# A change to a kernel

A Trainium2 kernel in Tile. Each change is traced through the code before it is run; then its result is given, and at the end why.

## The inputs

From the reference program:

~~~python
D_MODEL = 1024
BATCH = 1
SEQ = 256
DEPTH = 1
HEAD_DIM = 64
MIX_WIDTH = D_MODEL
ATT_HEADS = 8
GDN_HEADS = 8
ATT_WIDTH = ATT_HEADS * HEAD_DIM
GDN_WIDTH = GDN_HEADS * HEAD_DIM
MOBA_BLOCK = 256
MOBA_TOPK = 3
MOBA_QCHUNK = 32
GDN_CHUNK = 64
CONV_WIDTH = 4
D_FF = 4 * D_MODEL
REL_BUCKETS = 32
REL_MAX_EXACT = 16
REL_MAX_DIST = 128
EPS = 1e-6
IN_SIZES = [ATT_WIDTH, ATT_WIDTH, ATT_WIDTH, 3 * GDN_WIDTH, GDN_WIDTH, GDN_HEADS, GDN_HEADS]
IN_COLS = sum(IN_SIZES)
CONV_WIDTH_2 = D_MODEL
CONV_K = 3
RET_HEADS = 4
RET_QK_DIM = D_MODEL // RET_HEADS
RET_V_DIM = 2 * RET_QK_DIM
RET_QK = RET_HEADS * RET_QK_DIM
RET_V = RET_HEADS * RET_V_DIM
CHUNK = 128
ROPE_BASE = 10000.0
D_FF_2 = -(-8 * D_MODEL // (3 * 256)) * 256
IN_SIZES_2 = (CONV_WIDTH_2, CONV_WIDTH_2, CONV_WIDTH_2, RET_QK, RET_QK, RET_V, RET_V, D_MODEL, D_MODEL)
N_IN = sum(IN_SIZES_2)
_drawn_inputs = setup_inputs
def setup_inputs(seed=0):
    out = dict(first_inputs(seed))
    for name, value in second_inputs(seed + 1).items():
        if name != "x":
            out[name + "_2"] = value
    return out
def setup_inputs(seed=0):
    import zlib
    import numpy as np
    out = dict(_drawn_inputs(seed))
    spreads = {}
    factors = {'g_ret_2': 6.306, 'g_ffn_2': 3.732}
    for name, (base, spread) in spreads.items():
        noise = np.random.default_rng([zlib.crc32(name.encode()), seed]).standard_normal(out[name].shape)
        drawn = base * np.exp(spread * noise) if base else spread * noise
        out[name] = __import__('jax').numpy.asarray(drawn.astype(out[name].dtype))
    for name, factor in factors.items():
        out[name] = (out[name] * factor).astype(out[name].dtype)
    return out
~~~

## The kernel

This version passes the check below.

~~~python
import math
from contextlib import ExitStack, contextmanager
import numpy as np
import concourse.bass as bass
import concourse.tile as tile
from concourse import mybir
from concourse._compat import with_exitstack
from concourse.masks import make_identity
F32 = mybir.dt.float32
F32R = mybir.dt.float32r
AF = mybir.ActivationFunctionType
ALU = mybir.AluOpType
AX = mybir.AxisListType
PSUM = bass.MemoryType.PSUM
S = 256
D = 1024
NH = 8
EPS = 1e-6
NEG = -1e30
FF1 = 4096
FF2 = 2816
GATE_H = ("sq", "sq", "xh", None, "ln")
GATE_L = ("xs", "xs", "xl", None, "g")
TAIL = 4
GMAJ = (0, 1)
FILL = (10, 2, 0.6, 1.3)
BANKS = {"mm": 3, "sd": 3, "at": 2}
SLOTS = {"t": 24, "g": 22, "j": 2, "n": 4, "h": 5, "k": 8}
def shape_constants():
    p = np.arange(128)
    i, c = p % 64, p // 64
    j = np.arange(64)
    f32 = np.float32
    items = {}
    freqs = f32(10000.0) ** (-np.arange(0, 256, 2, dtype=f32) / f32(256))
    ang = np.arange(S, dtype=f32)[None, :] * freqs[:, None].astype(f32)
    items["cos"] = np.cos(ang)
    items["sin"] = np.sin(ang)
    items["tri"] = i[:, None] <= j[None, :]
    items["ones_bd"] = c[:, None] == c[None, :]
    items["ntri"] = -1.0 * ((c[:, None] == c[None, :]) & (p[:, None] <= p[None, :]))
    items["aft"] = (c[:, None] == c[None, :]) & (p[:, None] > p[None, :])
    for s in (16, 32):
        items[f"lev{s}"] = (
            (i[:, None] // (2 * s) == j[None, :] // (2 * s))
            & (i[:, None] % (2 * s) >= s)
            & (j[None, :] % (2 * s) < s)
        )
    items["eye16"] = np.tile((np.arange(16)[:, None] == np.arange(16)[None, :]).reshape(1, 256), (128, 1))
    n = np.arange(S)
    m = np.arange(2)[None, :, None] * 128 + p[:, None, None]
    items["dpos"] = np.maximum(n[None, None, :] - m, 0).reshape(128, -1)
    items["dneg"] = np.maximum(m - n[None, None, :], 0).reshape(128, -1)
    items["rmask"] = (i[:, None] // 16) == np.arange(4)[None, :]
    items["chunk"] = c[:, None] == np.arange(2)[None, :]
    d = np.arange(256)
    big = 16 + (np.log(np.maximum(d, 1).astype(f32) / f32(16)) / f32(math.log(8.0)) * f32(16)).astype(np.int32)
    bucket = np.where(d < 16, d, np.minimum(big, 31))
    hot = np.zeros((128, 256))
    hot[:32] = np.arange(32)[:, None] == bucket[None, :]
    items["hot"] = hot
    order = ("tri", "ones_bd", "ntri", "aft", "chunk", "rmask", "lev16", "lev32", "eye16", "hot",
             "cos", "sin", "dpos", "dneg")
    offs, cols, o = {}, [], 0
    for k in order:
        v = items[k]
        w = v.shape[1]
        if o % 512 + w > 512 or k == "cos":
            cols.append(np.zeros((128, -o % 512), f32))
            o += -o % 512
        offs[k] = (o, w)
        cols.append(v.astype(f32))
        o += w
    return np.ascontiguousarray(np.concatenate(cols, axis=1)), offs
CONST, COFF = shape_constants()
NMIX = COFF["cos"][0] // 512
@with_exitstack
def body(ctx: ExitStack, tc: tile.TileContext, I: dict, cst: bass.AP, out: bass.AP, dbg=None):
    nc = tc.nc
    P = 128
    def dump(name, ap):
        if dbg is not None:
            dbg(name, ap)
    const = ctx.enter_context(tc.tile_pool(name="const", bufs=1))
    wpool = ctx.enter_context(tc.tile_pool(name="wpool", bufs=1))
    xpool = ctx.enter_context(tc.tile_pool(name="xpool", bufs=1))
    small = ctx.enter_context(tc.tile_pool(name="small", bufs=3))
    psum = ctx.enter_context(tc.tile_pool(name="psum", bufs=1, space=PSUM))
    dram = ctx.enter_context(tc.tile_pool(name="dram", bufs=1, space=bass.MemoryType.DRAM))
    uid = [0]
    def nm(s):
        uid[0] += 1
        return f"{s}_{uid[0]}"
    def T2(name, dt=F32, shape=None, tag="t"):
        return xpool.tile(shape or [P, 512], dt, tag=tag, name=nm(name), bufs=SLOTS[tag])
    def G2(name, dt=F32, shape=None):
        return T2(name, dt, shape, "g")
    def T1(name, tag="h"):
        return xpool.tile([P, 256], F32, tag=tag, name=nm(name), bufs=SLOTS[tag])
    def sm(name, n):
        return small.tile([P, n], F32, tag=f"{name}{n}", name=nm(name))
    def bank(tag):
        return psum.tile([P, 512], F32, tag=tag, name=nm(tag), bufs=BANKS[tag])
    def mmps():
        return bank("mm")
    def sdps():
        return bank("sd")
    def atps():
        return bank("at")
    def act(o, i, f, **kw):
        nc.scalar.activation(o, i, f, **kw)
    def tt(o, a, b, op, eng=None):
        (eng or nc.vector).tensor_tensor(o, a, b, op=op)
    def stt(o, a, s, b, op0, op1):
        nc.vector.scalar_tensor_tensor(o, a, s, b, op0=op0, op1=op1)
    MUL, ADD, SUB, MAX = ALU.mult, ALU.add, ALU.subtract, ALU.max
    x = xpool.tile([P, 2, D], F32, tag="x", name="x")
    xin = I["x"][0].rearrange("(t p) d -> p t d", p=P)
    for t in range(2):
        for gs in (slice(0, 512), slice(512, D)):
            nc.sync.dma_start(x[:, t, gs], xin[:, t, gs])
    last, started = {}, []
    @contextmanager
    def after(what):
        if what in last:
            with tc.issue_after(last[what].ins):
                yield
        else:
            yield
    def row_bcast(name, eng=None):
        a = I[name]
        h = [xpool.tile([P, 512], F32, tag="wb", name=nm("wb"), bufs=4) for _ in range(2)]
        with after("pow"):
            for i in range(2):
                (eng or nc.gpsimd).dma_start(h[i], bass.AP(tensor=a.tensor, offset=a.offset + i * 512,
                                                           ap=[[0, P], [1, 512]]))
        return h
    wb_pre = row_bcast("pre_mix_norm", nc.scalar)
    ident = const.tile([P, P], F32, name="ident")
    make_identity(nc, ident)
    neghalf = const.tile([P, 32], F32, name="neghalf")
    nc.gpsimd.memset(neghalf, -0.5)
    ones = const.tile([P, P], F32, name="ones")
    nc.gpsimd.memset(ones, 1.0)
    zero = const.tile([P, 256], F32, name="zero")
    nc.gpsimd.memset(zero, 0.0)
    act(zero[:, 0:1], zero[:, 0:1], AF.Square)
    CT = {}
    def load_consts(first, n):
        for i in range(first, first + n):
            CT[i] = T2("cs")
            with after("pow"):
                nc.gpsimd.dma_start(CT[i], cst[:, i * 512:(i + 1) * 512])
    def C(name):
        o, w = COFF[name]
        return CT[o // 512][:, o % 512:o % 512 + w]
    def load_w(w, k0, nk, c0, ncol):
        raw = wpool.tile([P, nk, ncol], F32, tag="raw", name=nm("raw"), bufs=3)
        nc.sync.dma_start(raw, w[k0 * P:(k0 + nk) * P, c0:c0 + ncol].rearrange("(k p) n -> p k n", p=P))
        H = wpool.tile([P, nk, ncol], F32R, tag="wh", name=nm("wh"), bufs=6)
        L = wpool.tile([P, nk, ncol], F32R, tag="wl", name=nm("wl"), bufs=6)
        n = len(started)
        started.append(1)
        with after(GATE_H[n] if n < len(GATE_H) else None):
            act(H, raw, AF.Copy)
        with after(GATE_L[n] if n < len(GATE_L) else None):
            tt(L, raw, H.bitcast(F32), SUB)
        return H, L
    def mm(o, a, b, start=True, stop=True):
        nc.tensor.matmul(o, a, b, start=start, stop=stop)
    def mm3(o, lh, ll, rh, rl, start, stop):
        mm(o, lh, rh, start, False)
        mm(o, lh, rl, False, False)
        mm(o, ll, rh, False, stop)
    class Chan:
        def __init__(self, n, name, tags="tt"):
            self.h, self.l = [], []
            self.grow(n, name, tags)
        def grow(self, n, name, tags):
            self.h += [T2(name + "h", F32R, [P, 2, S], tags[0]) for _ in range(n // 2)]
            self.l += [T2(name + "l", F32R, [P, 2, S], tags[1]) for _ in range(n // 2)]
        def at(self, k, t=None):
            s = slice(0, S) if t is None else slice(t * P, (t + 1) * P)
            return self.h[k // 2][:, k % 2, s], self.l[k // 2][:, k % 2, s]
    def gemm_tok_steps(w, c0, X, evac):
        ps = [mmps() for _ in range(2)]
        for q in range(4):
            H, L = load_w(w, 2 * q, 2, c0, 512)
            for t in range(2):
                for k in range(2):
                    kk = 2 * q + k
                    mm3(ps[t], *X.at(kk, t), H[:, k, :], L[:, k, :], kk == 0, kk == 7)
            if q == 3:
                for t in range(2):
                    evac(t, ps[t])
            yield 2.6
    def gemm_ch_steps(w, c0, X, evac):
        ps = mmps()
        for f in range(2):
            H, L = load_w(w, 0, 8, c0 + f * P, P)
            o = ps[:, f * 256:(f + 1) * 256]
            for k in range(8):
                XH, XL = X.at(k)
                mm(o, H[:, k, :], XH, k == 0, False)
                mm(o, H[:, k, :], XL, False, False)
                mm(o, L[:, k, :], XH, False, k == 7)
            if f == 1:
                evac(ps)
            yield 2.6
    def gemm_tok(*a):
        for _ in gemm_tok_steps(*a):
            pass
    def gemm_ch(*a):
        for _ in gemm_ch_steps(*a):
            pass
    class GemmK:
        def __init__(self, w, nk):
            self.w, self.nk, self.k, self.ps, self.held = w, nk, 0, None, {}
        def load(self, kk):
            if self.ps is None:
                self.ps = [[mmps(), mmps()], [mmps(), atps()]]
            if kk not in self.held:
                self.held[kk] = load_w(self.w, kk, 1, 0, D)
            return self.held[kk]
        def use(self, X, kk, t, g):
            H, L = self.load(kk)
            gs = slice(g * 512, (g + 1) * 512)
            mm3(self.ps[t][g], *X.at(kk, t), H[:, 0, gs], L[:, 0, gs], kk == 0, kk == self.nk - 1)
        def step(self, X):
            for t in range(2):
                for g in range(2):
                    self.use(X, self.k, t, g)
            self.k += 1
        def finish(self, X, tail=((0, TAIL), (1, TAIL))):
            while self.k < self.nk - sum(c for t, c in tail if t == 0):
                self.step(X)
            at = [self.k, self.k]
            for n, (t, c) in enumerate(tail):
                ks = range(at[t], at[t] + c)
                at[t] += c
                if at[t] == self.nk and t in GMAJ:
                    for kk in ks:
                        self.load(kk)
                    for g in range(2):
                        for kk in ks:
                            self.use(X, kk, t, g)
                else:
                    for kk in ks:
                        for g in range(2):
                            self.use(X, kk, t, g)
            return self.ps
    def gemm_k(w, nk, X, *a):
        return GemmK(w, nk).finish(X, *a)
    def gemm_head(groups, X):
        ps = [[None] * 2 for _ in groups]
        def use(gr, q, t, H, L):
            if q == 0:
                ps[gr][t] = atps() if (gr, t) == (0, 1) else mmps()
            for k in range(2):
                kk = 2 * q + k
                mm3(ps[gr][t], *X.at(kk, t), H[:, k, :], L[:, k, :], kk == 0, kk == 7)
            if q == 3:
                groups[gr][2](t, ps[gr][t])
        chunks = [(gr, q) for gr in range(2) for q in range(4)]
        for part in (chunks[:6], chunks[6:]):
            W = [load_w(groups[gr][0], 2 * q, 2, groups[gr][1], 512) for gr, q in part]
            for t in range(2):
                for (gr, q), hl in zip(part, W):
                    use(gr, q, t, *hl)
    def rstd(o, ss, n, dim):
        ms = sm("ms", n)
        nc.vector.tensor_scalar(ms, ss, 1.0 / dim, EPS, op0=MUL, op1=ADD)
        tt(o, ms, neghalf[:, :n], ALU.pow, nc.gpsimd)
    def split_T(ps, X, k0, t, scale=None):
        for j in range(2):
            v = ps[:, j * 256:(j + 1) * 256].rearrange("p (k n) -> p k n", k=2)
            hv = X.h[k0 // 2 + j][:, :, t * P:(t + 1) * P]
            lv = X.l[k0 // 2 + j][:, :, t * P:(t + 1) * P]
            if scale is None:
                last["xh"] = nc.scalar.activation(hv, v, AF.Copy)
                last["xl"] = nc.vector.tensor_tensor(lv, v, hv.bitcast(F32), op=SUB)
            else:
                act(hv, v, AF.Copy, scale=scale)
                stt(lv, v, scale, hv.bitcast(F32), MUL, SUB)
    GS = [slice(0, 512), slice(512, D)]
    def rms_of(srcs):
        ss = sm("ss", 2)
        for i in range(2):
            last["sq"] = nc.scalar.activation(T2("junk", tag="j"), srcs[i], AF.Square, scale=1.0 / 32, accum_out=ss[:, i:i + 1])
        ms, r = sm("ms", 1), sm("r", 1)
        stt(ms, ss[:, 0:1], EPS, ss[:, 1:2], ADD, ADD)
        last["pow"] = nc.gpsimd.tensor_tensor(r, ms, neghalf[:, :1], op=ALU.pow)
        return r
    def rms_row(xt, wb):
        r = rms_of([xt[:, gs] for gs in GS])
        xs = [T2("xs", tag="n") for _ in range(2)]
        for i in range(2):
            tt(xs[i], xt[:, GS[i]], wb[i], MUL)
        for i in range(2):
            last["xs"] = nc.vector.tensor_scalar(xs[i], xs[i], r, None, op0=MUL)
        return xs
    def rms_T(xt, wb, X, t):
        for i, xs in enumerate(rms_row(xt, wb)):
            ps = atps() if i else sdps()
            for k in range(4):
                nc.tensor.transpose(ps[:, k * P:(k + 1) * P], xs[:, k * P:(k + 1) * P], ident)
            split_T(ps, X, 4 * i, t)
    def post_norm_add(ps, wb, xt):
        r = rms_of(ps)
        tmp = [T2("pw", tag="n") for _ in range(2)]
        for i in range(2):
            tt(tmp[i], ps[i], wb[i], MUL)
        for i in range(2):
            stt(xt[:, GS[i]], tmp[i], r, xt[:, GS[i]], MUL, ADD)
    X = Chan(8, "xT")
    for t in range(2):
        rms_T(x[:, t, :], wb_pre, X, t)
    load_consts(0, 1)
    rows = const.tile([P, P], F32, name="rows")
    nc.gpsimd.memset(rows, 0.0)
    gnw_ = I["gdn_norm_w"]
    with after("pow"):
        nc.gpsimd.dma_start(rows[0:48, :], I["conv_w"][0].rearrange("j (f p) -> (j f) p", p=P))
        nc.gpsimd.dma_start(rows[48:72, :], I["w_conv_2"][0].rearrange("j (f p) -> (j f) p", p=P))
        nc.gpsimd.dma_start(rows[72:88, :], I["g_ret_2"][0].rearrange("(f p) -> f p", p=P))
        nc.gpsimd.dma_start(rows[88:89, :], bass.AP(tensor=gnw_.tensor, offset=gnw_.offset, ap=[[0, 2], [1, 64]]))
    chan = const.tile([P, P], F32, name="chan")
    tap1 = lambda j, f: chan[:, j * 12 + f:j * 12 + f + 1]
    tap2 = lambda j, f: chan[:, 48 + j * 8 + f:49 + j * 8 + f]
    gret = lambda f: chan[:, 72 + f:73 + f]
    gnw = chan[:, 88:89]
    def head_scalars(names):
        h = const.tile([P, 8 * 2 if names[0] == "A_log" else 8], F32, name=nm("hs"))
        w = h.shape[1] // 2
        with after("pow"):
            for i, n in enumerate(names):
                a = I[n]
                nc.gpsimd.dma_start(h[:, i * w:(i + 1) * w], bass.AP(tensor=a.tensor, offset=a.offset, ap=[[0, P], [1, w]]))
        return h
    hs = head_scalars(("A_log", "dt_bias"))
    load_consts(1, NMIX - 1)
    def log1p_exp_neg_abs(src, n):
        a, u, w, l, d, rw = (sm("lp" + c, n) for c in "auwldr")
        act(a, src, AF.Abs)
        act(u, a, AF.Exp, scale=-1.0)
        nc.vector.tensor_scalar(w, u, 1.0, None, op0=ADD)
        last["ln"] = nc.scalar.activation(l, w, AF.Ln)
        stt(d, w, -1.0, u, ADD, SUB)
        nc.vector.reciprocal(rw, w)
        tt(d, d, rw, MUL)
        tt(l, l, d, SUB)
        return l
    w_in = I["w_in"][0]
    def h8(ap):
        return ap.rearrange("p (h d) -> p h d", h=8)
    def a4(ap):
        return ap.rearrange("p (a n) -> p a n", a=4)
    def hb(ap):
        return ap[:, :, None].to_broadcast([P, 8, 64])
    def cb(name):
        return C(name)[:, None, :].to_broadcast([P, 8, 64])
    def pe(ap, e):
        return ap.rearrange("p (a e d) -> p a e d", a=4, e=2)[:, :, e, :]
    Y, Z, V = [None] * 6, [None] * 2, [None] * 2
    QT, KT = [None] * 2, [None] * 2
    BIAS, LG, PT = {}, {}, {}
    mix = Chan(0, "mix")
    def qkv(i):
        def conv_evac(ps):
            acc = T2("acc", tag="j")
            y = T2("y", tag="n")
            for j in range(2):
                f = 2 * i + j
                xp = ps[:, j * S:(j + 1) * S]
                a = acc[:, j * S:(j + 1) * S]
                act(a, xp, AF.Copy, scale=tap1(3, f))
                for tap, sh in ((2, 1), (1, 2), (0, 3)):
                    stt(a[:, sh:], xp[:, :S - sh], tap1(tap, f), a[:, sh:], MUL, ADD)
            act(y, acc, AF.Silu)
            Y[i] = y.rearrange("p (j n) -> p j n", j=2)
            dump(f"y{i}", y)
        yield from gemm_ch_steps(w_in, 1536 + 256 * i, X, conv_evac)
    def att_in(i):
        def qk_evac(ps):
            s_ = T2("aqk")
            act(s_, ps, AF.Copy)
            (QT if i < 2 else KT)[i % 2] = s_.rearrange("p (a n) -> p a n", a=2)
        yield from gemm_ch_steps(w_in, 256 * i, X, qk_evac)
    def z_in():
        def z_evac(t, ps):
            Z[t] = T2("z")
            act(Z[t], ps, AF.Silu)
        yield from gemm_tok_steps(w_in, 3072, X, z_evac)
    def v_in():
        def v_evac(t, ps):
            V[t] = T2("av")
            act(V[t], ps, AF.Copy)
        yield from gemm_tok_steps(w_in, 1024, X, v_evac)
    vd = dram.tile([8, 512], F32, name="vd")
    def bias_in():
        relT = const.tile([32, 8], F32, name="relT")
        with after("pow"):
            nc.gpsimd.dma_start(relT, I["rel_bias"].rearrange("h b -> b h"))
        vps = sdps()
        mm(vps[:8, :256], relT, C("hot")[:32, :])
        vec = T2("vec", tag="j")
        nc.gpsimd.memset(vec, NEG)
        nc.vector.tensor_copy(vec[:8, 127:383], vps[:8, :256])
        nc.gpsimd.dma_start(vd, vec[:8, :])
    def bias_tile(a, e):
        v = vd[:, :]
        b = T2("bias")
        nc.gpsimd.dma_start(b, bass.AP(tensor=v.tensor, offset=v.offset + (4 * a + e) * 512,
                                       ap=[[1, P], [1024, 2], [1, 256]]))
        BIAS[a, e] = b.rearrange("p (a k) -> p a k", a=2)[:, :, ::-1]
    def logits(a, e):
        er = slice(e * 64, (e + 1) * 64)
        pl0, pl1 = atps(), atps()
        for j in range(2):
            q_, k_ = QT[a][er, j, :], KT[a][er, j, :]
            mm(pl0[:, j * P:(j + 1) * P], q_[:, 0:P], k_[:, 0:P])
            mm(pl1[:, j * S:(j + 1) * S], q_[:, P:S], k_)
        bs = BIAS[a, e]
        lg0, lg1 = T1("lg0", "k"), T2("lg1")
        l0 = lg0.rearrange("p (j k) -> p j k", j=2)
        l1 = lg1.rearrange("p (j k) -> p j k", j=2)
        stt(l0, pl0[:, 0:S].rearrange("p (j k) -> p j k", j=2), 0.125, bs[:, :, P:S], MUL, ADD)
        stt(l1, pl1.rearrange("p (j k) -> p j k", j=2), 0.125, bs, MUL, ADD)
        nm_, sm_, rs_ = sm("nmx", 4), sm("sme", 4), sm("rse", 4)
        nc.vector.tensor_reduce(nm_[:, 0:2], l0, axis=AX.X, op=MAX, negate=True)
        nc.vector.tensor_reduce(nm_[:, 2:4], l1, axis=AX.X, op=MAX, negate=True)
        for j in range(2):
            act(l0[:, j, :], l0[:, j, :], AF.Exp, bias=nm_[:, j:j + 1], accum_out=sm_[:, j:j + 1])
            act(l1[:, j, :], l1[:, j, :], AF.Exp, bias=nm_[:, 2 + j:3 + j], accum_out=sm_[:, 2 + j:3 + j])
        nc.vector.reciprocal(rs_, sm_)
        for j in range(2):
            nc.vector.tensor_scalar(l0[:, j, :], l0[:, j, :], rs_[:, j:j + 1], None, op0=MUL)
            nc.vector.tensor_scalar(l1[:, j, :], l1[:, j, :], rs_[:, 2 + j:3 + j], None, op0=MUL)
        LG[a, e] = l0, l1
        yield 1.3
    def probs_T(a, e):
        l0, l1 = LG[a, e]
        pt0, pt1 = T2("pt0"), T1("pt1", "k")
        pp, pp1 = atps(), atps()
        for j in range(2):
            nc.tensor.transpose(pp[:, j * S:j * S + P], l0[:, j, :], ident)
            nc.tensor.transpose(pp[:, j * S + P:(j + 1) * S], l1[:, j, 0:P], ident)
            nc.tensor.transpose(pp1[:, j * P:(j + 1) * P], l1[:, j, P:S], ident)
        act(pt0, pp, AF.Copy)
        act(pt1, pp1[:, 0:S], AF.Copy)
        PT[a, e] = pt0.rearrange("p (j n) -> p j n", j=2), pt1.rearrange("p (j n) -> p j n", j=2)
        yield 0.7
    def att_out(a):
        mix.grow(2, "mix", "tt")
        po = atps()
        for j in range(2):
            for e in range(2):
                er = slice(e * 64, (e + 1) * 64)
                h = 2 * (2 * a + j) + e
                hc = slice(h * 64, (h + 1) * 64)
                mm(po[er, j * S:(j + 1) * S], V[0][:, hc], PT[a, e][0][:, j, :], True, False)
                mm(po[er, j * S + P:(j + 1) * S], V[1][:, hc], PT[a, e][1][:, j, :], False, True)
        act(mix.h[a], po.rearrange("p (j n) -> p j n", j=2), AF.Copy)
        tt(mix.l[a], po.rearrange("p (j n) -> p j n", j=2), mix.h[a].bitcast(F32), SUB)
        dump(f"oatt{a}", mix.h[a].bitcast(F32).rearrange("p j n -> p (j n)"))
        yield 2.0
    def fill():
        yield from qkv(2)
        yield from qkv(3)
        yield "k"
        yield from qkv(0)
        bias_in()
        yield from qkv(1)
        yield "q"
        yield from qkv(4)
        yield from qkv(5)
        yield "v"
        bias_tile(0, 0)
        yield from att_in(0)
        yield from att_in(2)
        yield from logits(0, 0)
        bias_tile(0, 1)
        yield from att_in(1)
        yield from logits(0, 1)
        bias_tile(1, 0)
        yield from z_in()
        yield "z"
        yield from probs_T(0, 0)
        yield from att_in(3)
        yield from logits(1, 0)
        bias_tile(1, 1)
        yield from probs_T(0, 1)
        yield from v_in()
        yield from logits(1, 1)
        yield from att_out(0)
        yield from probs_T(1, 0)
        yield from w_out_steps(2)
        yield from probs_T(1, 1)
        yield from att_out(1)
    side, passed = fill(), set()
    def go(what):
        while what not in passed if isinstance(what, str) else what > 0:
            c = next(side, None)
            if c is None:
                return
            if isinstance(c, str):
                passed.add(c)
            elif not isinstance(what, str):
                what -= c
    wout = GemmK(I["w_out"][0], 8)
    def w_out_steps(upto):
        while wout.k < upto:
            wout.step(mix)
            yield 2.6
    H, L = load_w(w_in, 0, 8, 3584, 16)
    pab = sdps()
    for k in range(8):
        XH, XL = X.at(k)
        mm(pab[:16, :S], H[:, k, :], XH, k == 0, False)
        mm(pab[:16, :S], H[:, k, :], XL, False, False)
        last["pab"] = nc.tensor.matmul(pab[:16, :S], L[:, k, :], XH, start=False, stop=k == 7)
    abT = T1("abT")
    last["ab"] = nc.vector.tensor_copy(abT[:16, :S], pab[:16, :S])
    go(0.1)
    with after("pab"):
        pc = sdps()
        nc.tensor.transpose(pc[:, :P], rows, ident)
    nc.vector.tensor_copy(chan, pc[:, :P])
    pab2 = sdps()
    for t in range(2):
        nc.tensor.transpose(pab2[:, t * 16:(t + 1) * 16], abT[:16, t * P:(t + 1) * P], ident[:16, :16])
    ab = sm("ab", 32)
    nc.vector.tensor_copy(ab, pab2[:, :32])
    ab = ab.rearrange("p (t c) -> p t c", t=2)
    nA = sm("nA", 8)
    with after("xh"):
        act(nA, hs[:, 0:8], AF.Exp)
    xa = sm("xa", 16)
    tt(xa.rearrange("p (t h) -> p t h", t=2), ab[:, :, 0:8], hs[:, None, 8:16].to_broadcast([P, 2, 8]), ADD)
    beta = sm("beta", 16)
    act(beta.rearrange("p (t h) -> p t h", t=2), ab[:, :, 8:16], AF.Exp, scale=-1.0)
    nc.vector.tensor_scalar(beta, beta, 1.0, None, op0=ADD)
    nc.vector.reciprocal(beta, beta)
    sp = log1p_exp_neg_abs(xa, 16)
    stt(sp, xa, 0.0, sp, MAX, ADD)
    g = sm("g", 16)
    last["g"] = nc.vector.scalar_tensor_tensor(
        g.rearrange("p (t h) -> p t h", t=2), sp.rearrange("p (t h) -> p t h", t=2), -1.0,
        nA[:, None, :].to_broadcast([P, 2, 8]), op0=MUL, op1=MUL)
    dump("g", g)
    dump("beta", beta)
    go(4)
    def tile_h(ap, t):
        return ap[:, t * 8:(t + 1) * 8]
    R1 = [G2("R1") for _ in range(2)]
    for t in range(2):
        tt(h8(R1[t]), hb(tile_h(g, t)), cb("tri"), MUL)
    gm = sm("gm", 32)
    tt(gm.rearrange("p (t c h) -> p t c h", t=2, c=2),
       g.rearrange("p (t h) -> p t h", t=2)[:, :, None, :].to_broadcast([P, 2, 2, 8]),
       C("chunk")[:, None, :, None].to_broadcast([P, 2, 2, 8]), MUL)
    EU, EB, EA = [], [], []
    for t in range(2):
        px = sdps()
        mm(px, C("ones_bd"), R1[t], True, False)
        mm(h8(px), C("ntri"), hb(tile_h(g, t)), False, True)
        ea = G2("ea")
        act(ea, px, AF.Abs)
        EA.append(ea)
    pg = sdps()
    mm(pg[:, 0:16], C("ntri"), g)
    mm(pg[:, 16:32], C("aft"), g)
    mm(pg[:, 32:64], ones, gm)
    for t in range(2):
        ee = G2("ee")
        act(ee, EA[t], AF.Exp, scale=-1.0)
        eb = G2("eb")
        tt(h8(eb), h8(ee), hb(tile_h(beta, t)), MUL, nc.gpsimd)
        eu = G2("eu")
        tt(h8(eu), h8(ee), cb("tri"), MUL, nc.gpsimd)
        EU.append(eu)
        EB.append(eb)
        dump(f"eu{t}", eu)
    EC, ER, GL, FB = sm("ec", 16), sm("er", 16), sm("gl", 32), sm("fb", 16)
    act(EC, pg[:, 0:16], AF.Exp, scale=-1.0)
    act(ER, pg[:, 16:32], AF.Exp)
    act(GL, pg[:, 32:64], AF.Exp)
    tt(FB, beta, EC, MUL)
    go(4)
    def tok_major(i0, t):
        ps = sdps()
        for f in range(4):
            nc.tensor.transpose(ps[:, f * P:(f + 1) * P], Y[i0 + f // 2][:, f % 2, t * P:(t + 1) * P], ident)
        return ps
    def inv_norm(p_, name):
        sq = G2("sq")
        act(sq, p_, AF.Square)
        ss = sm("ss" + name, 8)
        nc.vector.tensor_reduce(ss, h8(sq), axis=AX.X, op=ADD)
        r = sm("rn" + name, 8)
        rstd(r, ss, 8, 1.0)
        return r
    def turned(src):
        ps = sdps()
        for a in range(4):
            nc.tensor.transpose(ps[:, a * P:(a + 1) * P], src[:, a * P:(a + 1) * P], ident)
        return ps
    def pair_products(kt, rt, out, scale):
        ga = sdps(), sdps()
        for c in range(2):
            cr = slice(c * 64, (c + 1) * 64)
            for a in range(4):
                for e in range(2):
                    er = slice(e * 64, (e + 1) * 64)
                    mm(ga[e][cr, a * 64:(a + 1) * 64], a4(kt)[er, a, cr], a4(rt)[er, a, cr])
        for e in range(2):
            tt(pe(out, e), a4(ga[e][:, 0:256]), pe(scale, e), MUL)
    UN, BS = 64 * 65, 16 * 65
    md, td, ud = (dram.tile([128, BS], F32, name=n) for n in ("md", "td", "ud"))
    def in_units(d, t, c):
        d = d[:, :]
        return bass.AP(tensor=d.tensor, offset=d.offset + (16 * t + c) * UN, ap=[[64, 64], [2 * UN, 8], [1, 64]])
    def in_blocks(d):
        d = d[:, :]
        return bass.AP(tensor=d.tensor, offset=d.offset, ap=[[BS, P], [64, 16], [1, 16]])
    go("k")
    KBE, KD, KT_, MM, BL = [], [], [], [], []
    for d in (td, ud):
        with after("g"):
            nc.gpsimd.dma_start(d[:, :].rearrange("p (r n) -> p r n", r=5),
                                zero[:, None, :208].to_broadcast([P, 5, 208]))
    go(1)
    pk = [tok_major(2, t) for t in range(2)]
    rk = [inv_norm(pk[t], "k") for t in range(2)]
    go(2.6)
    kn = [G2("kn") for t in range(2)]
    for t in range(2):
        tt(h8(kn[t]), h8(pk[t]), hb(rk[t]), MUL)
    for t in range(2):
        kt = G2("kt")
        act(kt, turned(kn[t]), AF.Copy)
        KT_.append(kt)
    go(2.6)
    for t in range(2):
        m = G2("m")
        pair_products(KT_[t], KT_[t], m, EB[t])
        MM.append(m)
        for c in range(2):
            nc.sync.dma_start(in_units(md, t, c), h8(m)[c * 64:(c + 1) * 64])
        dump(f"kn{t}", kn[t])
        dump(f"m{t}", m)
    def units(ps, lhs, rhs):
        for h in range(8):
            for c in range(2):
                cr, hc = slice(c * 64, (c + 1) * 64), slice(h * 64, (h + 1) * 64)
                mm(ps[cr, hc], lhs(cr, hc), rhs(cr, hc))
    tb_, ub_, mb_, tmp_ = (T1(n) for n in ("tb", "ub", "mb", "tmpb"))
    tb, ub, mb, tmp = (z_.rearrange("p (i j) -> p i j", i=16) for z_ in (tb_, ub_, mb_, tmp_))
    nc.gpsimd.tensor_copy(tb_, C("eye16"))
    nc.sync.dma_start(mb, in_blocks(md))
    for j in range(15):
        n, w = 15 - j, j + 1
        tt(tmp[:, :n, :w], mb[:, j + 1:, j:j + 1].to_broadcast([P, n, w]),
           tb[:, j:j + 1, :w].to_broadcast([P, n, w]), MUL, nc.gpsimd)
        tt(tb[:, j + 1:, :w], tb[:, j + 1:, :w], tmp[:, :n, :w], SUB, nc.gpsimd)
    nc.gpsimd.tensor_copy(ub, tb.rearrange("p i j -> p j i"))
    nc.sync.dma_start(in_blocks(td), tb)
    nc.sync.dma_start(in_blocks(ud), ub)
    for t in range(2):
        kbe, kd = G2("kbe"), G2("kd")
        tt(h8(kbe), h8(kn[t]), hb(tile_h(FB, t)), MUL, nc.gpsimd)
        tt(h8(kd), h8(kn[t]), hb(tile_h(ER, t)), MUL, nc.gpsimd)
        KBE.append(kbe)
        KD.append(kd)
        bl = []
        for s in (16, 32):
            b = G2("b")
            tt(h8(b), h8(MM[t]), cb(f"lev{s}"), MUL, nc.gpsimd)
            bl.append(b)
        BL.append(bl)
    go("q")
    go(1)
    VB, AT, QDT = [], [], []
    pq = [tok_major(0, t) for t in range(2)]
    rq = [inv_norm(pq[t], "q") for t in range(2)]
    go(2.6)
    qn, qd = [G2("qn") for t in range(2)], [G2("qd") for t in range(2)]
    for t in range(2):
        fq, fqd = sm("fq", 8), sm("fqd", 8)
        nc.vector.tensor_scalar(fq, rq[t], 0.125, None, op0=MUL)
        tt(fqd, fq, tile_h(EC, t), MUL)
        tt(h8(qn[t]), h8(pq[t]), hb(fq), MUL)
        tt(h8(qd[t]), h8(pq[t]), hb(fqd), MUL)
        dump(f"qn{t}", qn[t])
    qt = []
    for t in range(2):
        qt.append(G2("qt"))
        act(qt[t], turned(qn[t]), AF.Copy)
        QDT.append(G2("qdt"))
        act(QDT[t], turned(qd[t]), AF.Copy)
    go(1.3)
    for t in range(2):
        at = G2("at")
        pair_products(KT_[t], qt[t], at, EU[t])
        AT.append(at)
        dump(f"at{t}", at)
    go("v")
    go(1)
    for t in range(2):
        vb = G2("vb")
        tt(h8(vb), h8(tok_major(4, t)), hb(beta[:, t * 8:(t + 1) * 8]), MUL)
        VB.append(vb)
    go(FILL[0])
    U, T = [None] * 2, [None] * 2
    for t in range(2):
        T[t], U[t] = G2("T"), G2("U")
        for d, o in ((ud, U[t]), (td, T[t])):
            for c in range(2):
                nc.sync.dma_start(h8(o)[c * 64:(c + 1) * 64], in_units(d, t, c))
        dump(f"u16{t}", U[t])
    go(FILL[1])
    for si, s in enumerate((16, 32)):
        q, pt = [None] * 2, [None] * 2
        for t in range(2):
            ps = sdps()
            b, u0 = BL[t][si], U[t]
            units(ps, lambda cr, hc: b[cr, hc], lambda cr, hc: u0[cr, hc])
            q[t] = G2("Q")
            act(q[t], ps, AF.Copy)
        go(FILL[2])
        tn = [None] * 2
        for t in range(2):
            qq, t0 = q[t], T[t]
            if s < 32:
                pt = sdps()
                units(pt, lambda cr, hc: qq[cr, hc], lambda cr, hc: t0[cr, hc])
                tn[t] = G2("T")
                tt(tn[t], t0, pt, SUB)
        for t in range(2):
            qq, t0, u0 = q[t], T[t], U[t]
            pu = sdps()
            units(pu, lambda cr, hc: t0[cr, hc], lambda cr, hc: qq[cr, hc])
            U[t] = G2("U")
            tt(U[t], u0, pu, SUB)
        T = tn
        go(FILL[2])
    for t in range(2):
        dump(f"u{t}", U[t])
    USB, WT = [], []
    for t in range(2):
        pu = sdps()
        units(pu, lambda cr, hc: U[t][cr, hc], lambda cr, hc: VB[t][cr, hc])
        us = G2("us")
        act(us, pu, AF.Copy)
        wt = G2("wt")
        for c in range(2):
            cr = slice(c * 64, (c + 1) * 64)
            pw = sdps()
            for h in range(8):
                hc = slice(h * 64, (h + 1) * 64)
                e, a = h % 2, h // 2
                mm(pw[e * 64:(e + 1) * 64, a * 64:(a + 1) * 64], KBE[t][cr, hc], U[t][cr, hc])
            act(wt[:, c * 256:(c + 1) * 256], pw[:, :256], AF.Copy)
        USB.append(us)
        WT.append(wt.rearrange("p (c a n) -> p c a n", c=2, a=4))
        dump(f"us{t}", us)
        dump(f"wt{t}", wt)
    go("z")
    mixg = Chan(4, "mixg", "gg")
    ST = [G2("st") for _ in range(2)]
    for s_ in ST:
        nc.gpsimd.memset(s_, 0.0)
    def gdn_out(t, po):
        sq = G2("sq")
        act(sq, po, AF.Square)
        ss = sm("oss", 8)
        nc.vector.tensor_reduce(ss, h8(sq), axis=AX.X, op=ADD)
        ro = sm("ro", 8)
        rstd(ro, ss, 8, 64)
        og = G2("og")
        tt(h8(og), h8(po), hb(ro), MUL)
        tt(og, og, Z[t], MUL)
        dump(f"og{t}", og)
        yield
        split_T(turned(og), mixg, 0, t, gnw)
        yield
    late = iter(())
    for t in range(2):
        po = sdps()
        vn = USB[t]
        for c in range(2):
            n = 2 * t + c
            cr = slice(c * 64, (c + 1) * 64)
            So, Sn = ST[(n + 1) % 2], ST[n % 2]
            if n > 0:
                pw = sdps()
                for a in range(4):
                    ac = slice(a * P, (a + 1) * P)
                    mm(pw[cr, ac], WT[t][:, c, a, :], So[:, ac])
                tt(vn[cr, :], vn[cr, :], pw[cr, :], SUB)
                go(FILL[3])
                next(late, None)
            if n < 3:
                pst = sdps()
                for a in range(4):
                    ac = slice(a * P, (a + 1) * P)
                    mm(pst[:, ac], KD[t][cr, ac], vn[cr, ac])
                for e in range(2):
                    er = slice(e * 64, (e + 1) * 64)
                    dv = lambda ap: ap[er, :].rearrange("p (a e d) -> p a e d", a=4, e=2)[:, :, e, :]
                    if n == 0:
                        nc.vector.tensor_copy(dv(Sn), dv(pst))
                    else:
                        glv = GL[er, t * 16 + c * 8:t * 16 + (c + 1) * 8].rearrange("p (a e) -> p a e", e=2)[:, :, e:e + 1]
                        tt(dv(Sn), dv(So), glv.to_broadcast([64, 4, 64]), MUL, nc.gpsimd)
                        tt(dv(Sn), dv(Sn), dv(pst), ADD)
            for a in range(4):
                ac = slice(a * P, (a + 1) * P)
                if n > 0:
                    mm(po[cr, ac], QDT[t][:, a * P + c * 64:a * P + (c + 1) * 64], So[:, ac], True, False)
                for e in range(2):
                    hc = slice((2 * a + e) * 64, (2 * a + e + 1) * 64)
                    mm(po[cr, hc], AT[t][cr, hc], vn[cr, hc], n == 0, n == 0 or e == 1)
            if n < 3:
                go(FILL[3])
                next(late, None)
        late = gdn_out(t, po)
    next(late)
    go(1e9)
    next(late)
    mix.h += mixg.h
    mix.l += mixg.l
    ps = wout.finish(mix)
    wb1, wb2 = row_bcast("post_mix_norm"), row_bcast("pre_mlp_norm")
    X = Chan(8, "xT")
    for t in range(2):
        post_norm_add(ps[t], wb1, x[:, t, :])
        rms_T(x[:, t, :], wb2, X, t)
    dump("x1", x[:, 0, :])
    hid = Chan(28, "hid", "gt")
    hid.grow(4, "hid", "gg")
    def up_tok(c):
        def evac(t, ps):
            r, hf = G2("relu"), G2("hf")
            act(r, ps, AF.Relu)
            stt(hf, ps, 0.0, r, MAX, MUL)
            split_T(turned(hf), hid, 4 * c, t)
        return I["w_up"][0], 512 * c, evac
    gemm_head([up_tok(0), up_tok(1)], X)
    for i in range(4, 16):
        def up_evac(ps, i=i):
            r, hf = G2("relu"), G2("hf")
            act(r, ps, AF.Relu)
            stt(hf, ps, 0.0, r, MAX, MUL)
            hv = hf.rearrange("p (j n) -> p j n", j=2)
            act(hid.h[i], hv, AF.Copy)
            tt(hid.l[i], hv, hid.h[i].bitcast(F32), SUB)
        gemm_ch(I["w_up"][0], 256 * i, X, up_evac)
    load_consts(NMIX, 3)
    dl = head_scalars(("dec_f_2", "dec_b_2"))
    lg = sm("lg", 8)
    lp = log1p_exp_neg_abs(dl, 8)
    stt(lg, dl, 0.0, lp, ALU.min, SUB)
    DEC = []
    for h in range(4):
        dd = T2("dec")
        nc.vector.tensor_scalar(dd, C("dneg"), lg[:, 4 + h:5 + h], None, op0=MUL)
        stt(dd, C("dpos"), lg[:, h:h + 1], dd, MUL, ADD)
        act(dd, dd, AF.Exp)
        DEC.append(dd)
    ps = gemm_k(I["w_down"][0], 32, hid)
    wb1, wb2 = row_bcast("post_mlp_norm"), row_bcast("g_mix_2")
    X = Chan(8, "xT")
    for t in range(2):
        post_norm_add(ps[t], wb1, x[:, t, :])
        rms_T(x[:, t, :], wb2, X, t)
    dump("x2", x[:, 0, :])
    w2 = I["w_in_2"][0]
    VH = [[None] * 4 for _ in range(2)]
    VL = [[None] * 4 for _ in range(2)]
    def v_in2(h):
        def evac(t, ps):
            VH[t][h], VL[t][h] = G2("vh", F32R), G2("vl", F32R)
            act(VH[t][h], ps, AF.Copy)
            tt(VL[t][h], ps, VH[t][h].bitcast(F32), SUB)
        return w2, 5120 + 512 * h, evac
    gemm_head([v_in2(0), v_in2(1)], X)
    def cos2(n):
        return C(n)[:, None, :].to_broadcast([P, 2, S])
    QR, KR = [], []
    for i in range(8):
        def rot_evac(ps, i=i):
            v = ps.rearrange("p (j n) -> p j n", j=2)
            a_, b_, r_ = T2("ra"), T2("rb"), G2("rot")
            av, bv, rv = (z_.rearrange("p (j n) -> p j n", j=2) for z_ in (a_, b_, r_))
            tt(av, v, cos2("cos"), MUL)
            tt(bv, v, cos2("sin"), MUL)
            tt(rv[:, 0, :], av[:, 0, :], bv[:, 1, :], SUB)
            tt(rv[:, 1, :], bv[:, 0, :], av[:, 1, :], ADD)
            (QR if i < 4 else KR).append(rv)
            dump(f"rot{i}", r_)
        gemm_ch(w2, 3072 + 256 * i, X, rot_evac)
    PH, PL = [], []
    for h in range(4):
        ps = sdps()
        for m in range(2):
            for k in range(2):
                mm(ps[:, m * S:(m + 1) * S], KR[h][:, k, m * P:(m + 1) * P], QR[h][:, k, :], k == 0, k == 1)
        pf, ph, pl = T2("pf"), T2("ph", F32R), T2("pl", F32R)
        stt(pf, ps, 0.0625, DEC[h], MUL, MUL)
        act(ph, pf, AF.Copy)
        tt(pl, pf, ph.bitcast(F32), SUB)
        PH.append(ph)
        PL.append(pl)
    for h in (2, 3):
        gemm_tok(*v_in2(h)[:2], X, v_in2(h)[2])
    RN = [[None] * 4 for _ in range(2)]
    for h in range(4):
        for t in range(2):
            ps = sdps()
            for m in range(2):
                o = m * S + t * P
                mm3(ps, PH[h][:, o:o + P], PL[h][:, o:o + P], VH[m][h], VL[m][h], m == 0, m == 1)
            st = sm("bst", 6)
            nc.vector.bn_stats(out=st, in_=ps)
            mv = sm("bmv", 2)
            nc.vector.bn_aggr(out=mv, in_=st)
            r, nb = sm("lnr", 1), sm("lnb", 1)
            rstd(r, mv[:, 1:2], 1, 1.0)
            stt(nb, mv[:, 0:1], -1.0, r, MUL, MUL)
            RN[t][h] = T2("rn")
            act(RN[t][h], ps, AF.Identity, scale=r, bias=nb)
            dump(f"rn{t}{h}", RN[t][h])
    for h in range(4):
        def sw_evac(t, ps, h=h):
            s_ = G2("sw")
            act(s_, ps, AF.Silu)
            tt(RN[t][h], RN[t][h], s_, MUL)
        gemm_tok(w2, 7168 + 512 * h, X, sw_evac)
    yr = Chan(16, "yr", "tg")
    for h in range(4):
        for j in range(2):
            ps = sdps()
            for i in range(2):
                f = 2 * j + i
                for t in range(2):
                    nc.tensor.transpose(ps[:, i * S + t * P:i * S + (t + 1) * P],
                                        RN[t][h][:, f * P:(f + 1) * P], ident)
            for i in range(2):
                f = 4 * h + 2 * j + i
                v = ps[:, i * S:(i + 1) * S]
                hv, lv = yr.at(f)
                act(hv, v, AF.Copy, scale=gret(f))
                stt(lv, v, gret(f), hv.bitcast(F32), MUL, SUB)
    cv = Chan(8, "cv")
    for i in range(4):
        xc = G2("xc")
        gemm_ch(w2, 256 * i, X, lambda ps: act(xc, ps, AF.Copy))
        u = xpool.tile([P, 2, S + 2], F32, tag="cu", name=nm("cu"), bufs=2)
        with after("pow"):
            nc.gpsimd.memset(u, 0.0)
        xv = xc.rearrange("p (j n) -> p j n", j=2)
        gemm_ch(w2, 2048 + 256 * i, X,
                lambda ps: tt(u[:, :, 1:S + 1], ps.rearrange("p (j n) -> p j n", j=2), xv, MUL))
        acc = G2("cacc")
        for j in range(2):
            f = 2 * i + j
            a = acc[:, j * S:(j + 1) * S]
            nc.vector.tensor_scalar(a, u[:, j, 0:S], tap2(0, f), None, op0=MUL)
            for tap in (1, 2):
                stt(a, u[:, j, tap:tap + S], tap2(tap, f), a, MUL, ADD)
        def gb_evac(ps, i=i, acc=acc):
            yf = G2("cy")
            tt(yf, ps, acc, MUL)
            yv = yf.rearrange("p (j n) -> p j n", j=2)
            act(cv.h[i], yv, AF.Copy)
            tt(cv.l[i], yv, cv.h[i].bitcast(F32), SUB)
            dump(f"cy{i}", yf)
        gemm_ch(w2, 1024 + 256 * i, X, gb_evac)
    GT = [[None] * 4 for _ in range(2)]
    for i in range(4):
        def gate_evac(t, ps, i=i):
            GT[t][i] = G2("gt")
            act(GT[t][i], ps, AF.Tanh, scale=0.5)
        gemm_tok(w2, 9216 + 512 * i, X, gate_evac)
    ps = gemm_k(I["w_a_out_2"][0], 8, cv)
    MA = [[None] * 2 for _ in range(2)]
    for t in range(2):
        for i in range(2):
            MA[t][i] = T2("ma", tag="n")
            stt(MA[t][i], GT[t][i], 1.0, ps[t][i], ADD, MUL)
    ps = gemm_k(I["w_r_out_2"][0], 16, yr)
    mg = Chan(8, "mg")
    for t in range(2):
        for i in range(2):
            mr = G2("mr")
            stt(mr, GT[t][2 + i], 1.0, ps[t][i], ADD, MUL)
            tt(mr, mr, MA[t][i], ADD)
            pt = sdps()
            for k in range(4):
                nc.tensor.transpose(pt[:, k * P:(k + 1) * P], mr[:, k * P:(k + 1) * P], ident)
            split_T(pt, mg, 4 * i, t, 0.5)
    ps = gemm_k(I["w_o_2"][0], 8, mg, ((0, 6), (1, 2), (0, 2), (1, 6)))
    wb1, wb2 = row_bcast("g_ffn_2"), row_bcast("g_final_2")
    X = Chan(8, "xT")
    for t in range(2):
        for i in range(2):
            gs = slice(i * 512, (i + 1) * 512)
            tt(x[:, t, gs], ps[t][i], x[:, t, gs], ADD)
        rms_T(x[:, t, :], wb1, X, t)
    dump("x3", x[:, 0, :])
    hid = Chan(22, "hid", "gt")
    SG = [None] * 2
    def gate_tok(t, ps):
        SG[t] = G2("sg")
        act(SG[t], ps, AF.Silu)
    def ff_tok(t, ps):
        hf = G2("hf")
        tt(hf, ps, SG[t], MUL)
        split_T(turned(hf), hid, 0, t)
    gemm_head([(I["w_ff_gate_2"][0], 0, gate_tok), (I["w_ff_up_2"][0], 0, ff_tok)], X)
    for i in range(2, 11):
        sg = G2("sg")
        gemm_ch(I["w_ff_gate_2"][0], 256 * i, X, lambda ps: act(sg, ps, AF.Silu))
        def ff_evac(ps, i=i, sg=sg):
            hf = G2("hf")
            tt(hf, ps, sg, MUL)
            hv = hf.rearrange("p (j n) -> p j n", j=2)
            act(hid.h[i], hv, AF.Copy)
            tt(hid.l[i], hv, hid.h[i].bitcast(F32), SUB)
        gemm_ch(I["w_ff_up_2"][0], 256 * i, X, ff_evac)
    ps = gemm_k(I["w_ff_down_2"][0], 22, hid)
    for t in range(2):
        for i in range(2):
            gs = slice(i * 512, (i + 1) * 512)
            tt(x[:, t, gs], ps[t][i], x[:, t, gs], ADD)
        for i, xs in enumerate(rms_row(x[:, t, :], wb2)):
            nc.sync.dma_start(out[0, t * P:(t + 1) * P, GS[i]], xs)
_INS = [
    "x", "w_in", "w_out", "conv_w", "A_log", "dt_bias", "gdn_norm_w", "rel_bias", "pre_mix_norm", "post_mix_norm",
    "pre_mlp_norm", "post_mlp_norm", "w_up", "w_down", "g_mix_2", "w_in_2", "w_conv_2", "dec_f_2", "dec_b_2",
    "g_ret_2", "w_a_out_2", "w_r_out_2", "w_o_2", "g_ffn_2", "w_ff_gate_2", "w_ff_up_2", "w_ff_down_2", "g_final_2",
]
_OUTS = [((1, 256, 1024), "float32")]
def kernel(**inputs):
    import numpy as _np
    import concourse.bacc as _bacc
    import concourse.tile as _tile
    from concourse import mybir as _mybir
    from concourse.bass_utils import run_bass_kernel_spmd as _run
    nc = _bacc.Bacc("TRN2", target_bir_lowering=False, num_devices=1)
    arrays, args = {}, {}
    for name in _INS:
        a = _np.ascontiguousarray(inputs[name])
        arrays[f"in_{name}_dram"] = a
        args[name] = nc.dram_tensor(f"in_{name}_dram", a.shape, _mybir.dt.from_np(a.dtype), kind="ExternalInput").ap()
    arrays["in_const_dram"] = CONST
    cst = nc.dram_tensor("in_const_dram", CONST.shape, F32, kind="ExternalInput").ap()
    outs = [
        nc.dram_tensor(f"out_{i}_dram", shape, _mybir.dt.from_np(_np.dtype(dtype)), kind="ExternalOutput").ap()
        for i, (shape, dtype) in enumerate(_OUTS)
    ]
    with _tile.TileContext(nc) as tc:
        body(tc, args, cst, outs[0])
    r = _run(nc, [arrays], core_ids=[0])
    got = tuple(r.results[0][f"out_{i}_dram"] for i in range(len(_OUTS)))
    return got[0]
~~~

## The check

Each version is built for the chip and then run in the instruction-level simulator with its race detector on. The run must end, and the outputs must be finite and agree with the reference within bounds. A version can fail by a data race, a semaphore race, a deadlock, NaN or inf, wrong values, a read of memory that it has not written, or a refusal by the build. The simulator fills memory that was never written with NaN and refuses most reads of bytes that still belong to an earlier tile. Tile gives a tile its slot at its first write; tiles of one tag take their slots in the order in which the code first writes them, while other ready work may be reordered; a deadlock over slots is found when the kernel is built. The race detector takes semaphore waits and drains, with what follows from them, as order. Queue order serves between TensorE's matmuls and transposes, except in the row-tile case below; on another engine it does not order a compute instruction's write after an earlier compute instruction's read, whatever the distance. It also counts as data races, when nothing orders them, two engines on one PSUM bank and 32-partition quadrant, reads included; two matmuls from different row tiles of one tiling mode into one bank and quadrant; and two Pool instructions in which different Q7 cores both read or both write the same 16 partitions, the cores being counted from each operand's start partition. A wait on an engine's compute instruction covers its earlier compute instructions. Most reads of SBUF or PSUM bytes last written under another tensor's name are refused, padding included.

## Change 1, to the kernel above

~~~diff
--- before.py
+++ after.py
@@ -19,8 +19,9 @@
 NEG = -1e30
 FF1 = 4096
 FF2 = 2816
-GATE_H = ("sq", "sq", "xh", None, "ln")
-GATE_L = ("xs", "xs", "xl", None, "g")
+GATE_H = ("sq", "sq", "sq", "xh", "xh")
+GATE_L = ("xs", "xs", "xs", "xl", "xl")
+FILL0 = (2.6, 2.6, 2.6)
 TAIL = 4
 GMAJ = (0, 1)
 FILL = (10, 2, 0.6, 1.3)
@@ -300,7 +301,9 @@
             last["xs"] = nc.vector.tensor_scalar(xs[i], xs[i], r, None, op0=MUL)
         return xs
     def rms_T(xt, wb, X, t):
-        for i, xs in enumerate(rms_row(xt, wb)):
+        row_T(rms_row(xt, wb), X, t)
+    def row_T(row, X, t):
+        for i, xs in enumerate(row):
             ps = atps() if i else sdps()
             for k in range(4):
                 nc.tensor.transpose(ps[:, k * P:(k + 1) * P], xs[:, k * P:(k + 1) * P], ident)
@@ -312,10 +315,11 @@
             tt(tmp[i], ps[i], wb[i], MUL)
         for i in range(2):
             stt(xt[:, GS[i]], tmp[i], r, xt[:, GS[i]], MUL, ADD)
+    xr = [rms_row(x[:, t, :], wb_pre) for t in range(2)]
+    load_consts(0, 1)
     X = Chan(8, "xT")
     for t in range(2):
-        rms_T(x[:, t, :], wb_pre, X, t)
-    load_consts(0, 1)
+        row_T(xr[t], X, t)
     rows = const.tile([P, P], F32, name="rows")
     nc.gpsimd.memset(rows, 0.0)
     gnw_ = I["gdn_norm_w"]
@@ -512,6 +516,7 @@
         while wout.k < upto:
             wout.step(mix)
             yield 2.6
+    go(2 * 2.6)
     H, L = load_w(w_in, 0, 8, 3584, 16)
     pab = sdps()
     for k in range(8):
@@ -519,9 +524,9 @@
         mm(pab[:16, :S], H[:, k, :], XH, k == 0, False)
         mm(pab[:16, :S], H[:, k, :], XL, False, False)
         last["pab"] = nc.tensor.matmul(pab[:16, :S], L[:, k, :], XH, start=False, stop=k == 7)
+    go("k")
     abT = T1("abT")
     last["ab"] = nc.vector.tensor_copy(abT[:16, :S], pab[:16, :S])
-    go(0.1)
     with after("pab"):
         pc = sdps()
         nc.tensor.transpose(pc[:, :P], rows, ident)
@@ -549,7 +554,6 @@
         nA[:, None, :].to_broadcast([P, 2, 8]), op0=MUL, op1=MUL)
     dump("g", g)
     dump("beta", beta)
-    go(4)
     def tile_h(ap, t):
         return ap[:, t * 8:(t + 1) * 8]
     R1 = [G2("R1") for _ in range(2)]
@@ -571,22 +575,7 @@
     mm(pg[:, 0:16], C("ntri"), g)
     mm(pg[:, 16:32], C("aft"), g)
     mm(pg[:, 32:64], ones, gm)
-    for t in range(2):
-        ee = G2("ee")
-        act(ee, EA[t], AF.Exp, scale=-1.0)
-        eb = G2("eb")
-        tt(h8(eb), h8(ee), hb(tile_h(beta, t)), MUL, nc.gpsimd)
-        eu = G2("eu")
-        tt(h8(eu), h8(ee), cb("tri"), MUL, nc.gpsimd)
-        EU.append(eu)
-        EB.append(eb)
-        dump(f"eu{t}", eu)
-    EC, ER, GL, FB = sm("ec", 16), sm("er", 16), sm("gl", 32), sm("fb", 16)
-    act(EC, pg[:, 0:16], AF.Exp, scale=-1.0)
-    act(ER, pg[:, 16:32], AF.Exp)
-    act(GL, pg[:, 32:64], AF.Exp)
-    tt(FB, beta, EC, MUL)
-    go(4)
+    go(FILL0[0])
     def tok_major(i0, t):
         ps = sdps()
         for f in range(4):
@@ -623,7 +612,6 @@
     def in_blocks(d):
         d = d[:, :]
         return bass.AP(tensor=d.tensor, offset=d.offset, ap=[[BS, P], [64, 16], [1, 16]])
-    go("k")
     KBE, KD, KT_, MM, BL = [], [], [], [], []
     for d in (td, ud):
         with after("g"):
@@ -632,7 +620,7 @@
     go(1)
     pk = [tok_major(2, t) for t in range(2)]
     rk = [inv_norm(pk[t], "k") for t in range(2)]
-    go(2.6)
+    go(FILL0[1])
     kn = [G2("kn") for t in range(2)]
     for t in range(2):
         tt(h8(kn[t]), h8(pk[t]), hb(rk[t]), MUL)
@@ -640,7 +628,22 @@
         kt = G2("kt")
         act(kt, turned(kn[t]), AF.Copy)
         KT_.append(kt)
-    go(2.6)
+    for t in range(2):
+        ee = G2("ee")
+        act(ee, EA[t], AF.Exp, scale=-1.0)
+        eb = G2("eb")
+        tt(h8(eb), h8(ee), hb(tile_h(beta, t)), MUL, nc.gpsimd)
+        eu = G2("eu")
+        tt(h8(eu), h8(ee), cb("tri"), MUL, nc.gpsimd)
+        EU.append(eu)
+        EB.append(eb)
+        dump(f"eu{t}", eu)
+    EC, ER, GL, FB = sm("ec", 16), sm("er", 16), sm("gl", 32), sm("fb", 16)
+    act(EC, pg[:, 0:16], AF.Exp, scale=-1.0)
+    act(ER, pg[:, 16:32], AF.Exp)
+    act(GL, pg[:, 32:64], AF.Exp)
+    tt(FB, beta, EC, MUL)
+    go(FILL0[2])
     for t in range(2):
         m = G2("m")
         pair_products(KT_[t], KT_[t], m, EB[t])
~~~

### Trace

1. The diff, hunk by hunk.
 - Constants: `GATE_H` and `GATE_L` get new keys for load numbers 2 to 4; `FILL0` is new.
 - `rms_T` is split into `rms_row` plus `row_T`; banks `sd` and `at`, tag `n`.
 - Both `rms_row` calls and `load_consts(0, 1)` now precede `X = Chan(8, "xT")` and the transposes; tags `n`, `j`, `t`.
 - `go(2 * 2.6)` is added before the `load_w` for `pab`.
 - `go("k")` is added after the `pab` matmuls, before `abT`, and `go(0.1)` is removed.
 - `go(4)` after `dump("beta", beta)` is removed.
 - The `ee`/`eb`/`eu` block and `EC, ER, GL, FB` move from before `tok_major` to after the `KT_` copies, and `go(FILL0[0])` takes the old place.
 - The old `go("k")` is removed; two `go(2.6)` become `FILL0[1]` and `FILL0[2]`. Banks touched: `sd`, with `pg` held longer.

2. Gates. `load_w` numbers its calls by `started`. In the new order, n=0 and 1 are `qkv(2)` f=0 and 1, n=2 is the `pab` weight, and n=3 and 4 are `qkv(3)`. The keys "sq", "xs", "xh" and "xl" are all set in `rms_of`, `rms_row` and `split_T`, which are traced earlier. Each edge points backwards to an instruction on the same engine: "sq" and "xh" are ScalarE instructions like `act(H, raw, AF.Copy)`, and "xs" and "xl" are VectorE ones like `tt(L, ...)`. No cycle comes from the gates.

3. Row split. Does tag `n` run short with both rows made before any transpose? `xs` takes two tiles per row, four in all, and `SLOTS["n"]` is 4. The next `n` tile is `y` of the first evacuation, traced after `row_T` has transposed all four. Each `xs` can be released by its own transposes. In `small`, `ss2`, `ms1` and `r1` get two tiles each against bufs 3. `junk` uses the two `j` slots in turn and nothing reads it later. `CT[0]` is one `t` tile, now first written before the eight X tiles; the count is unchanged at 9 of 24. This closes.

4. `go(2 * 2.6)`. With `what = 5.2`, the first `next(side)` runs `qkv(2)` through `gemm_ch_steps` f=0 and yields 2.6, leaving 2.6. As 2.6 > 0, the second `next` runs f=1. In that trip `if f == 1: evac(ps)` stands before `yield 2.6`, so `conv_evac` is traced within this call. `what` becomes 0 and the loop ends.

5. What does `conv_evac` read? For j=0, f = 2*2+0 = 4, and the first line is `act(a, xp, AF.Copy, scale=tap1(3, f))`. `tap1(3, 4)` is `chan[:, 3 * 12 + 4:41]`, column 40 of `chan`. The `stt` lines then read `tap1(2, 4)`, `tap1(1, 4)` and `tap1(0, 4)`, columns 28, 16 and 4. For j=1 the columns are 41, 29, 17 and 5.

6. Who writes `chan`, and when? `chan = const.tile([P, P], F32, name="chan")` only declares it. The memset and the DMAs go to `rows`, a different tile. The sole write is `nc.vector.tensor_copy(chan, pc[:, :P])`, which follows the transpose of `rows` into `pc`. In the new code that line stands after `go(2 * 2.6)`, after the `pab` matmuls, after `go("k")` and after `abT`.

7. Could the old text have had the same order? There the first advance of `fill()` was `go(0.1)`, one `next`, which ends at the f=0 yield of `qkv(2)` with no evacuation. The `chan` copy followed, and the next advance was `go(4)`. So the old code placed every `tap1` read after the write; the new code does not.

8. Could Tile move the copy ahead of the read? Dependencies come from access history in traced order. The read is traced first, so the later copy becomes a write after a read and must wait for it; it cannot supply its value. The tile has bufs=1 and one name, so no earlier content exists under `chan`. The `scale` operand of the ACTIVATE is therefore 128 words never written. `go("k")` repeats this: it runs `qkv(3)`, whose evacuation (f = 6, 7) reads columns 42 and 43 and their companions, still before the copy.

9. The remaining places. `pg` now spans `tok_major(2, t)`: `pg`, `pk[0]` and `pk[1]` fill the three `sd` banks. `go(FILL0[0])` runs `qkv(0)` f=0 and `go(1)` runs f=1. `go(FILL0[1])` resumes at `bias_in()`, whose `vps = sdps()` wants a fourth bank. Is there a cycle? `vps` can take the bank of `pk[0]`, which is released by `inv_norm` and `kn[0]`; neither needs an `sd` bank or anything from `bias_in`. `kn[0]` is other ready work and may be scheduled ahead. `turned(kn[0])` comes after `vps` in tag order, and `vps` is freed by the copy into `vec`. `pg` is freed by the `EC`, `ER` and `GL` activations, whose operands do not wait on a later `sd` tile. No deadlock appears.

10. The moved `ee` block. Outside the moved block, `EB` is used first in `pair_products(KT_[t], KT_[t], m, EB[t])`, `ER` and `FB` in the later `kbe`/`kd` loop, `EC` in `fqd`, and `EU` with the `at` tiles. All stand after the new position. `beta` and `EA` are still live there. This closes.

11. Weighing. The one fault is certain on every schedule: `tap1(3, 4)` reads `chan` before its only write is even traced. A bare NaN in an output is the second reading of the same fault, since unwritten bytes are NaN in the simulator, but the read itself is met first, at the evacuation of `qkv(2)`. The forecast is a failure on a read of memory never written.

Verdict before the run: it reads memory that it has not written, or goes out of bounds (chance of passing: 3 in 100).

### Result

The version read memory that it had not written, or went out of bounds.

~~~text
RuntimeError: Attempt to read data for sbuf tensor chan_175 (id: 37) accessed memory that's uninitialized
~~~

## Trying a fix

Steps 5 to 8 found this fault: `chan_175` in the message is the `chan` tile, read through `tap1(3, 4)` when `go(2 * 2.6)` traces the evacuation of `qkv(2)`. A repair must trace the `chan` copy before that evacuation; the early fills can stay.

~~~diff
--- before.py
+++ after.py
@@ -517,5 +517,9 @@
             wout.step(mix)
             yield 2.6
-    go(2 * 2.6)
+    go(2.6)
+    pc = sdps()
+    nc.tensor.transpose(pc[:, :P], rows, ident)
+    nc.vector.tensor_copy(chan, pc[:, :P])
+    go(2.6)
     H, L = load_w(w_in, 0, 8, 3584, 16)
     pab = sdps()
@@ -528,8 +532,4 @@
     abT = T1("abT")
     last["ab"] = nc.vector.tensor_copy(abT[:16, :S], pab[:16, :S])
-    with after("pab"):
-        pc = sdps()
-        nc.tensor.transpose(pc[:, :P], rows, ident)
-    nc.vector.tensor_copy(chan, pc[:, :P])
     pab2 = sdps()
     for t in range(2):
~~~

The first `go(2.6)` ends before any evacuation; then `rows` is transposed and `chan` written, so all `tap1` reads in `qkv(2)` and `qkv(3)` follow. `pc` takes its `sd` bank before `pab` and releases it by its own copy, so no slot cycle is added. The failing version was already built, which speaks against a deadlock around `vps`. The remaining risk is a fault that the early stop hid in the moved blocks. Chance of passing: 90 in 100.

The patched version passed the check.

The run confirms that writing `chan` between the two `go(2.6)` calls clears the refused read, and no second fault showed; the patched version was not run on a chip. This cures the fault and keeps the early fills. It gives up the `after("pab")` edge, so the transpose of `rows` is traced ahead of the `pab` matmuls. Placing the block before both advances would also give the order; no run tested that.

## Why change 1 failed

Tile takes dependencies from access history in traced order, so a write traced after a read can only follow it and cannot supply its value. That rule and the code's order decide the case. Before the change, `go(0.1)` stopped ahead of any evacuation and the `chan` copy preceded `go(4)`. A chip would be harmed: it would use whatever bytes lay in `chan` as convolution taps (not run).

The trace in hindsight. Steps 4 to 6 decided it, with step 8 ruling out a rescue by reordering; step 7 shows the old order. The column numbers hold: 40, 28, 16, 4 for f = 4 and 41, 29, 17, 5 for f = 5.

Step 9 found no slot deadlock, leaning on `kn[0]` being "other ready work" that may be scheduled ahead. The failing version was built and got as far as reading `chan`, and the patched version keeps that `sd` order from `pab2` on and passes, so the doubt is settled for this code. The gates, the row split and the moved `ee` block also stand in the patched version.

To carry over. When a generator of filler work is advanced earlier, or by more, list every tile its evacuation callbacks read, and check that the write of each is traced before the callback reads it, either before the advance or earlier within it.
